# A change to a kernel

A Trainium2 kernel in Tile. Each change is traced through the code before it is run; then its result is given, and at the end why.

## The inputs

From the reference program:

~~~python
D_MODEL = 1024
BATCH = 1
SEQ = 512
DEPTH = 2
HEAD_DIM = 64
BLOCK = 128
A_HEADS = 8
A_KV = 2
WINDOW = 128
B_HEADS = 8
B_KV = 2
GRID_W = 64
C_WIDTH = 512
C_GROUPS = 4
C_GROUP_DIM = C_WIDTH // C_GROUPS
CHUNK = 128
N_BRANCH = 3
BRANCH_WIDTH = 512
ROPE_THETA = 10000.0
MEM_LEN = 256
X_HEADS = 4
X_HEAD_DIM = 128
X_WIDTH = X_HEADS * X_HEAD_DIM
D_FF = 2816
CONV_W = 3
ALPHA = (2 * DEPTH) ** 0.25
BETA = (8 * DEPTH) ** -0.25
LN_EPS = 1e-5
RMS_EPS = 1e-6
A_Q_W = A_HEADS * HEAD_DIM
A_KV_W = A_KV * HEAD_DIM
B_Q_W = B_HEADS * HEAD_DIM
B_KV_W = B_KV * HEAD_DIM
IN_SIZES = (A_Q_W, A_KV_W, A_KV_W, B_Q_W, B_KV_W, B_KV_W, 2 * C_WIDTH, N_BRANCH * D_MODEL)
D_IN = sum(IN_SIZES)
kernel_name = "hybrid_gated_window_axial_gmlp_encoder"
_drawn_inputs = setup_inputs
def setup_inputs(seed: int = 0) -> dict:
    key = jax.random.key(seed)
    ks = jax.random.split(key, 26)
    def nrm(k, shape, scale):
        return jax.random.normal(k, shape, dtype=jnp.float32) * scale
    L = DEPTH
    return {
        "x": nrm(ks[0], (BATCH, SEQ, D_MODEL), 1.0),
        "mem": nrm(ks[1], (BATCH, MEM_LEN, D_MODEL), 1.0),
        "w_in": nrm(ks[2], (L, D_MODEL, D_IN), D_MODEL ** -0.5),
        "b_gate": nrm(ks[3], (L, N_BRANCH * D_MODEL), 0.1),
        "a_sink": nrm(ks[4], (L, A_HEADS), 1.0),
        "b_q_gain": 1.0 + nrm(ks[5], (L, HEAD_DIM), 0.02),
        "b_k_gain": 1.0 + nrm(ks[6], (L, HEAD_DIM), 0.02),
        "c_ln_g": 1.0 + nrm(ks[7], (L, C_WIDTH), 0.02),
        "c_ln_b": nrm(ks[8], (L, C_WIDTH), 0.02),
        "c_ws": nrm(ks[9], (L, C_GROUPS, CHUNK, CHUNK), CHUNK ** -0.5),
        "c_bs": 1.0 + nrm(ks[10], (L, C_GROUPS, CHUNK), 0.02),
        "w_branch": nrm(ks[11], (L, N_BRANCH, BRANCH_WIDTH, D_MODEL), BRANCH_WIDTH ** -0.5),
        "w_mix_out": nrm(ks[12], (L, D_MODEL, D_MODEL), BETA * D_MODEL ** -0.5),
        "ln1_g": 1.0 + nrm(ks[13], (L, D_MODEL), 0.02),
        "ln1_b": nrm(ks[14], (L, D_MODEL), 0.02),
        "x_wq": nrm(ks[15], (L, D_MODEL, X_WIDTH), D_MODEL ** -0.5),
        "x_wkv": nrm(ks[16], (L, D_MODEL, 2 * X_WIDTH), D_MODEL ** -0.5),
        "x_wo": nrm(ks[17], (L, X_WIDTH, D_MODEL), BETA * X_WIDTH ** -0.5),
        "ln2_g": 1.0 + nrm(ks[18], (L, D_MODEL), 0.02),
        "ln2_b": nrm(ks[19], (L, D_MODEL), 0.02),
        "f_w_up": nrm(ks[20], (L, D_MODEL, 2 * D_FF), D_MODEL ** -0.5),
        "f_conv_k": nrm(ks[21], (L, CONV_W, 2 * D_FF), CONV_W ** -0.5),
        "f_conv_b": nrm(ks[22], (L, 2 * D_FF), 0.02),
        "f_w_down": nrm(ks[23], (L, D_FF, D_MODEL), BETA * D_FF ** -0.5),
        "ln3_g": 1.0 + nrm(ks[24], (L, D_MODEL), 0.02),
        "ln3_b": nrm(ks[25], (L, D_MODEL), 0.02),
    }
def setup_inputs(seed=0):
    import zlib
    import numpy as np
    out = dict(_drawn_inputs(seed))
    spreads = {}
    factors = {'b_gate': 5.629,
     'a_sink': 32.198,
     'b_q_gain': 8.0,
     'b_k_gain': 8.0,
     'c_ln_g': 8.0,
     'c_ln_b': 21.757,
     'c_bs': 8.0,
     'f_conv_b': 6.126}
    for name, (base, spread) in spreads.items():
        noise = np.random.default_rng([zlib.crc32(name.encode()), seed]).standard_normal(out[name].shape)
        drawn = base * np.exp(spread * noise) if base else spread * noise
        out[name] = __import__('jax').numpy.asarray(drawn.astype(out[name].dtype))
    for name, factor in factors.items():
        out[name] = (out[name] * factor).astype(out[name].dtype)
    return out
~~~

## The kernel

This version passes the check below. Parts that the changes do not touch are left out, as marked.

~~~python
import math
from contextlib import ExitStack
import numpy as np
import concourse.bass as bass
import concourse.tile as tile
from concourse import mybir
from concourse._compat import with_exitstack
F32 = mybir.dt.float32
F32R = mybir.dt.float32r
AF = mybir.ActivationFunctionType
ALU = mybir.AluOpType
AX = mybir.AxisListType
P = 128
S = 512
NT = S // P
DM = 1024
KD = DM // P
NLAYER = 2
# ... lines 19 to 33 left out
def layer_chunks():
# ... lines 35 to 49 left out
    keys += [("down", c) for c in range(2 * NPAIR // 2)]
# ... lines 51 to 58 left out
class Step:
    def __init__(self, fn, chunks=(), urgent=False):
        self.fn = fn
        self.chunks = list(chunks)
        self.urgent = urgent
@with_exitstack
def encoder_kernel(ctx: ExitStack, tc: tile.TileContext, x_in, xt_in, mem_in, w_in, pp_in, ln_in, cln_in, ws_in, co_in, out):
# ... lines 66 to 68 left out
    wpool = ctx.enter_context(tc.tile_pool(name="wpool", bufs=N_WSLOT))
# ... lines 70 to 76 left out
    ps_t = ctx.enter_context(tc.tile_pool(name="ps_t", bufs=2, space=PSUM))
    X = {}
    xT = cpool.tile([P, NT, 2, KD, P], F32R, name="xT")
    dram = ctx.enter_context(tc.tile_pool(name="dram", bufs=1, space=bass.MemoryType.DRAM))
    x_keep = dram.tile([S, DM], F32, name="x_keep")
    rope = cpool.tile([P, 2, NT, 64], F32, name="rope")
    btab = cpool.tile([P, 4, NT, 64], F32, name="btab")
# ... lines 84 to 89 left out
    def acc_tile(n=512):
        return ps_acc.tile([P, 512], F32, tag="acc", name="acc")
    def pv_tile():
        return ps_pv.tile([P, 512], F32, tag="pv", name="pv")
    def s_tile():
        return ps_s.tile([P, 512], F32, tag="s", name="s")
    def t_tile(dt=F32):
        return ps_t.tile([P, 4, P], dt, tag="t", name="t")
    def big_tile(shape, dt, name):
        return big.tile(shape, dt, tag="big", name=name)
# ... lines 100 to 116 left out
        nc.tensor.matmul(ps, lhsT=lh, rhs=rh, start=first, stop=False)
        nc.tensor.matmul(ps, lhsT=lh, rhs=rl, start=False, stop=False)
        nc.tensor.matmul(ps, lhsT=ll, rhs=rh, start=False, stop=last)
# ... lines 120 to 131 left out
    class Weights:
# ... lines 133 to 138 left out
        def plan(self, steps):
            for i, st in enumerate(steps):
                for key in st.chunks:
                    if key not in self.pos:
                        self.pos[key] = len(self.order)
                        self.order.append(key)
                        self.raw_order += raws_of(key)
                        self.last.append(i)
                        self.first.append(i)
                    else:
                        self.last[self.pos[key]] = i
        def load(self):
            key = self.raw_order[self.nl]
            while self.nl >= self.freed + N_RAW:
                self.late.pop(0)()
            r = wpool.tile([P, 1024], F32, tag="raw", name="raw", bufs=N_RAW)
# ... lines 155 to 158 left out
        def split(self):
# ... lines 160 to 172 left out
            def finish():
                for sl, r in lo:
                    split_lo(t[:, 1, sl], r, t[:, 0, sl])
                for k in last_raws(key):
                    del self.raw[k]
                    self.done.add(k)
# ... lines 179 to 181 left out
            self.late.append(finish)
            self.tiles[j] = t
            self.ns += 1
        def finish_lo(self):
            while self.late:
                self.late.pop(0)()
        def split_sums(self, t, l, c):
# ... lines 189 to 194 left out
            elif i == 1:
                u = kv_p.tile([P, 512], F32, tag="k", name="usum")
                v.tensor_tensor(out=u, in0=ra[:, lo], in1=rb[:, lo], op=ALU.add)
                v.tensor_tensor(out=rb[:, lo], in0=rb[:, lo], in1=rb[:, hi], op=ALU.add)
                parts = [(hi, u), (lo, rb[:, lo])]
            elif i == 2:
                self.finish_lo()
                v.tensor_tensor(out=ra[:, lo], in0=ra[:, lo], in1=rb[:, lo], op=ALU.add)
                v.tensor_tensor(out=ra[:, hi], in0=ra[:, hi], in1=ra[:, lo], op=ALU.add)
# ... lines 204 to 216 left out
        def place(self, key):
            ap = self.apart_of(key)
            if ap is None:
                self.slots.append(self.ns)
                return wpool.tile([P, 2, 1024], F32R, tag="w", name="w")
            if ap[0] not in self.apart:
                self.apart[ap[0]] = big_tile([P, 2, 2, 1024], F32R, "wa")
# ... lines 224 to 232 left out
        def pump(self, step):
# ... lines 234 to 237 left out
            while self.late and (len(self.late) > new or self.first[self.nlo] <= step + 1):
                self.late.pop(0)()
# ... lines 240 to 261 left out
    def proj_fm(ps, key, hf=None):
        w = W.get(key, KD, P)
        ts = slice(0, NT) if hf is None else slice(2 * hf, 2 * hf + 2)
# ... lines 265 to 269 left out
    def xT_step(t):
        def fn():
            for i in range(2):
                pt = t_tile()
                for j in range(4):
                    k = 4 * i + j
                    nc.tensor.transpose(pt[:, j, :], X[0][:, t, k * P:(k + 1) * P], ident)
                evac_T(xT[:, t, 0, 4 * i:4 * i + 4, :], xT[:, t, 1, 4 * i:4 * i + 4, :], pt)
            pump()
        return Step(fn)
    ln_stats = {}
    def residual(t, half, ps):
        xs = X[0][:, t, half * 512:(half + 1) * 512]
        nc.vector.scalar_tensor_tensor(out=xs, in0=xs, scalar=ALPHA, in1=ps, op0=ALU.mult, op1=ALU.add)
# ... lines 284 to 286 left out
    def ln_finish(t, g, b):
        st = ln_stats.pop(t)
# ... lines 289 to 296 left out
        for hf in range(2):
            xt = X[0][:, t, hf * 512:hf * 512 + 512]
            nc.vector.scalar_tensor_tensor(out=xt, in0=xt, scalar=rs, in1=b[hf], op0=ALU.mult, op1=ALU.add)
    def bcast_row(dst, src):
        nc.scalar.dma_start(out=dst, in_=src)
    def load_ln(l, i, tiles=None):
# ... lines 303 to 316 left out
            if nb == 1:
                nc.vector.tensor_tensor(out=o4[:, :, 0, s, :], in0=s4[:, :, 0, 1 - s, :],
                                        in1=n4[:, 0, s, :][:, None, :].to_broadcast([P, nh, w]), op=ALU.mult)
            else:
                nc.vector.tensor_tensor(out=o4[:, :, :, s, :], in0=s4[:, :, :, 1 - s, :],
                                        in1=n4[:, :, s, :][:, None, :, :].to_broadcast([P, nh, nb, w]), op=ALU.mult)
# ... lines 323 to 334 stand in the diff
        last_layer = l == NLAYER - 1
        def params():
            dma = nc.sync if l == 0 else nc.scalar
            dma.dma_start(out=pp, in_=pp_in[l])
            act(hbias, pp[:, PP_GATE:PP_GATE + 24], AF.Copy, scale=0.5)
            cl = kv_p.tile([P, 2, 512], F32, tag="k", name="cln")
            dma.dma_start(out=cl[:, 0, :], in_=cln_in[l, 0].partition_broadcast(P))
            dma.dma_start(out=cl[:, 1, :], in_=cln_in[l, 1].partition_broadcast(P))
            R["cln"] = cl
            wr = p_tile(name="wsraw")
            dma.dma_start(out=wr, in_=ws_in[l])
            ws = kv_p.tile([P, 2, 4, P], F32R, tag="v", name="ws", bufs=2)
            wr3 = wr.rearrange("p (g i) -> p g i", g=4)
# ... lines 348 to 356 stand in the diff
            b4 = base.rearrange("p (c t d) -> p c t d", c=2, t=NT)
            for i in range(4):
                g = pp[:, PP_GAIN + i * 64:PP_GAIN + (i + 1) * 64]
                nc.gpsimd.tensor_tensor(out=btab[:, i], in0=b4[:, i % 2],
# ... lines 361 to 366 stand in the diff
                g = p_tile(name="gv")
                act(g, ps, AF.Gelu)
                st, mv = sm(6, "bn6"), sm(2, "mv")
                nc.vector.bn_stats(out=st, in_=g)
                nc.vector.bn_aggr(out=mv, in_=st)
                ve = sm(1, "ve")
# ... lines 373 to 376 left out
                nc.vector.scalar_tensor_tensor(out=g, in0=g, scalar=rs, in1=R["cln"][:, 1, :],
                                               op0=ALU.mult, op1=ALU.add)
                vc = R["vc"]
                split_hi(vc[:, 0, t, :], g)
                split_lo(vc[:, 1, t, :], g, vc[:, 0, t, :])
            return Step(fn, [K("v", c) for c in range(4)])
        def u_step(t):
            def fn():
                ps = acc_tile()
                proj_tm(ps, [K("u", c) for c in range(4)], 2, 512, t)
                pump()
                act(R["u"][:, t, :], ps, AF.Gelu)
            return Step(fn, [K("u", c) for c in range(4)])
        def sg_step(g):
            def fn():
                ps = pv_tile()
                ws, vc, u = R["ws"], R["vc"], R["u"]
                cs = slice(g * P, (g + 1) * P)
                mm3(ps, ws[:, 0, g, :], ws[:, 1, g, :], vc[:, 0, :, cs], vc[:, 1, :, cs], True, True)
                nc.vector.scalar_tensor_tensor(
                    out=u[:, :, cs], in0=ps.rearrange("p (n c) -> p n c", n=NT),
                    scalar=pp[:, PP_BS + g:PP_BS + g + 1], in1=u[:, :, cs], op0=ALU.add, op1=ALU.mult)
            return Step(fn)
        def tc_step(g):
            def fn():
                if g == 0:
                    R["C"] = big_tile([P, 2, 4, 512], F32R, "brC")
                pt = t_tile()
                for n in range(NT):
                    nc.tensor.transpose(pt[:, n, :], R["u"][:, n, g * P:(g + 1) * P], ident)
                p2 = pt.rearrange("p n c -> p (n c)")
                evac_T(R["C"][:, 0, g, :], R["C"][:, 1, g, :], p2)
                pump()
            return Step(fn)
        def q_step(nm, t):
            chunks = [K(nm + "q", c) for c in range(4)]
            def fn():
                if t == 0:
                    R["qs"] = big_tile([P, NT, 8, 128], F32R, "qs")
                ps = acc_tile()
                proj_tm(ps, chunks, 2, 512, t)
# ... lines 418 to 421 left out
                if nm == "a":
                    rope_rot(t1, t2, s3, rope[:, 0, t, :], rope[:, 1, t, :], 8, 32)
                    nc.gpsimd.tensor_tensor(out=t1, in0=t1, in1=t2, op=ALU.add)
                else:
                    rs = rms(s3, p_tile((P, 8, 64), name="rtn"), 8)
                    rope_rot(t1, t2, s3, btab[:, 0, t, :], btab[:, 1, t, :], 8, 16)
                    nc.gpsimd.tensor_tensor(out=t1, in0=t1, in1=t2, op=ALU.add)
# ... lines 429 to 432 left out
            return Step(fn, chunks)
        def rms(src, tmp, nh):
            act(tmp, src, AF.Square)
            ss = sm(nh, "ss%d" % nh)
            nc.vector.tensor_reduce(out=ss, in_=tmp, axis=AX.X, op=ALU.add)
            nc.vector.tensor_scalar(out=ss, in0=ss, scalar1=1.0 / 64, scalar2=RMS_EPS, op0=ALU.mult, op1=ALU.add)
            return rstd_of(ss, nh, "rs%d" % nh)[:, :, None].to_broadcast([P, nh, 64])
        def qT_step(nm, t):
            def fn():
                if t == 0:
                    R["Q"] = big_tile([P, 8, S], F32R, "Q")
                for i in range(2):
                    pt = t_tile(F32R)
                    for j in range(4):
                        nc.tensor.transpose(pt[:, j, :], R["qs"][:, t, 4 * i + j, :], ident_r)
                    dst = R["Q"][:, 4 * i:4 * i + 4, t * P:(t + 1) * P]
                    if i == 0:
                        split_hi(dst, pt.bitcast(F32))
                    else:
                        nc.vector.tensor_copy(dst, pt.bitcast(F32))
                pump()
            return Step(fn)
        def kv_step(nm, t):
            chunks = [K(nm + "kv", c) for c in range(2)]
            def fn():
                if t == 0:
                    R["V"] = kv_p.tile([P, NT, 2, 128], F32R, tag="v", name="V", bufs=2)
                acc = acc_tile()
                ps = acc[:, 0:256]
                proj_tm(ps, chunks, 4, 256, t)
# ... lines 463 to 470 left out
                if nm == "a":
                    rope_rot(t1, t2, s3, rope[:, 0, t, :], rope[:, 1, t, :], 2, 32)
                    nc.vector.tensor_tensor(out=t1, in0=t1, in1=t2, op=ALU.add)
                else:
                    rs = rms(s3, tk[:, 2], 2)
                    rope_rot(t1, t2, s3, btab[:, 2, t, :], btab[:, 3, t, :], 2, 16)
                    nc.vector.tensor_tensor(out=t1, in0=t1, in1=t2, op=ALU.add)
# ... lines 478 to 483 left out
            return Step(fn, chunks)
        def kT_step(t):
            def fn():
                if t == 0:
                    R["Kt"] = kv_p.tile([P, 4, S], F32R, tag="k", name="Kt")
                ks = R.pop(("ks", t))
                pt = t_tile(F32R)
                for i in range(4):
                    nc.tensor.transpose(pt[:, i, :], ks[:, i // 2, i % 2].rearrange("p a d -> p (a d)"), ident_r)
                nc.vector.tensor_copy(R["Kt"][:, :, t * P:(t + 1) * P], pt.bitcast(F32))
                pump()
            return Step(fn)
        def a_keys(q):
            return max(0, q - 1), min(NT - 1, q + 1)
        def aS_step(u):
            def fn():
# ... lines 500 to 503 left out
                for qi in range(2):
# ... lines 505 to 514 left out
                    nc.vector.tensor_tensor_reduce(out=pm, in0=ps, in1=mask[:, m0:m0 + w], op0=ALU.add, op1=ALU.max,
                                                   scale=1.0, scalar=-3e38, accum_out=mx[:, qi:qi + 1])
                    pr_t.append(pm)
                sink = pp[:, PP_SINK + h:PP_SINK + h + 1]
                nm = sm(2, "nm")
                nc.vector.tensor_scalar(out=nm, in0=mx, scalar1=sink, scalar2=-1.0, op0=ALU.max, op1=ALU.mult)
                es, ss = sm(2, "es"), sm(2, "ssum")
                for qi in range(2):
                    act(pr_t[qi], pr_t[qi], AF.Exp, bias=nm[:, qi:qi + 1], accum_out=ss[:, qi:qi + 1])
                act(es, nm, AF.Exp, bias=sink)
                nc.vector.tensor_tensor(out=ss, in0=ss, in1=es, op=ALU.add)
                rs = sm(2, "rsm")
                nc.vector.reciprocal(rs, ss)
                for qi in range(2):
                    nc.gpsimd.tensor_scalar(out=pr_t[qi], in0=pr_t[qi], scalar1=rs[:, qi:qi + 1], scalar2=0.0,
                                            op0=ALU.mult, op1=ALU.add)
                R["P", u] = pr_t
            return Step(fn, urgent=True)
        def aT_step(u):
            def fn():
                if u == 0:
                    R["PT"] = big_tile([P, 2, 10, P], F32R, "PTa")
                PT = R["PT"]
                pr = u % 2
                pr_t = R.pop(("P", u))
                for qi in range(2):
                    q = 2 * pr + qi
                    k0, k1 = a_keys(q)
                    nb = k1 - k0 + 1
                    pt = t_tile()
                    for i in range(nb):
                        nc.tensor.transpose(pt[:, i, :], pr_t[qi][:, i * P:(i + 1) * P], ident)
                    b0 = (0, 1, 4, 7)[q]
                    sl = slice(b0, b0 + 2 * nb - 1, 2)
                    evac_T(PT[:, 0, sl, :], PT[:, 1, sl, :], pt[:, 0:nb, :])
            return Step(fn, urgent=True)
        def evac_pv(nm, h, ps):
            b = 64 * (h % 2)
            if h == 0:
                R[nm] = big_tile([P, 2, 4, 512], F32R, "br" + nm)
# ... lines 555 to 558 left out
            nc.vector.tensor_tensor(out=o[b:b + 64, :], in0=ps[0:64, :], in1=o[b:b + 64, :], op=ALU.add)
            if h % 2 == 1:
                br = R[nm]
                evac_T(br[:, 0, h // 2, :], br[:, 1, h // 2, :], o)
        def aPV_step(h):
            def fn():
                ps = pv_tile()
                PT = R["PT"]
                base = (0, 2, 5, 8)
                n = 0
                for kt in range(NT):
                    q0, q1 = a_keys(kt)
                    nq = q1 - q0 + 1
                    for hl in range(2):
                        nc.tensor.matmul(ps[:, q0 * P:(q1 + 1) * P], lhsT=R["V"][:, kt, h // 4, :],
                                         rhs=PT[:, hl, base[kt]:base[kt] + nq, :],
                                         start=n == 0, stop=n == 7, skip_group_check=True)
                        n += 1
                evac_pv("A", h, ps)
            return Step(fn, urgent=True)
        def bS_step(u):
            def fn():
                h, pr = u // 2, u % 2
                kv = h // 4
                nm, ss = sm(2, "nm"), sm(2, "ssum")
                pr_t = []
                for qi in range(2):
# ... lines 586 to 590 left out
                    nc.vector.tensor_reduce(out=nm[:, qi:qi + 1], in_=ps, axis=AX.X, op=ALU.max, negate=True)
                    pm = pm_slot(2 * u + qi)
                    act(pm, ps, AF.Exp, bias=nm[:, qi:qi + 1], accum_out=ss[:, qi:qi + 1])
                    pr_t.append(pm)
                rs = sm(2, "rsm")
                nc.vector.reciprocal(rs, ss)
                for qi in range(2):
                    nc.gpsimd.tensor_scalar(out=pr_t[qi], in0=pr_t[qi], scalar1=rs[:, qi:qi + 1], scalar2=0.0,
                                            op0=ALU.mult, op1=ALU.add)
                R["P", u] = pr_t
            return Step(fn, urgent=True)
        def bT_step(u):
            def fn():
                if u == 0:
                    R["PT"] = big_tile([P, 2, 2, NT, 256], F32R, "PTb")
                PT = R["PT"][:, u % 2]
                pr_t = R.pop(("P", u))
                for qi in range(2):
                    pt = t_tile()
                    for i in range(NT):
                        nc.tensor.transpose(pt[:, i, :], pr_t[qi][:, i * P:(i + 1) * P], ident)
                    sl = slice(qi * P, (qi + 1) * P)
                    evac_T(PT[:, 0, :, sl], PT[:, 1, :, sl], pt)
            return Step(fn, urgent=True)
        def bPV_step(u):
            def fn():
                h, pr = u // 2, u % 2
                if pr == 0:
                    R["pv"] = pv_tile()
                ps = R["pv"][:, pr * 256:(pr + 1) * 256]
                PT = R["PT"][:, u % 2]
                for kt in range(NT):
                    for hl in range(2):
                        nc.tensor.matmul(ps, lhsT=R["V"][:, kt, h // 4, :], rhs=PT[:, hl, kt, :],
                                         start=kt == 0 and hl == 0, stop=kt == NT - 1 and hl == 1,
                                         skip_group_check=True)
                if pr == 1:
                    evac_pv("B", h, R.pop("pv"))
            return Step(fn, urgent=True)
        def ring():
            if "ring" not in R:
                R["ring"] = big_tile([P, 8, 512], F32, "ring")
# ... lines 633 to 637 left out
        def gate_step(n, m):
            i = n * 8 + m
            def fn():
                ps = acc_tile()
                proj_fm(ps, K("gate", i))
                pump()
                tg = tg_slot(n, m)
                act(tg, ps, AF.Tanh, bias=hbias[:, i:i + 1], scale=0.5)
                R["tg", n, m] = tg
            return Step(fn, [K("gate", i)])
        def br_step(n, m, stage):
            key = K("br", n * 4 + m // 2)
            def fn():
                ps = acc_tile()
# ... lines 652 to 657 left out
                tg = R.pop(("tg", n, m))
                if stage == 0:
                    if m == 0:
                        R["mg"] = big_tile([P, KD, S], F32, "mg")
                    nc.vector.scalar_tensor_tensor(out=R["mg"][:, m, :], in0=tg, scalar=1.0, in1=ps,
                                                   op0=ALU.add, op1=ALU.mult)
                    return
                mg = R["mg"][:, m, :]
                nc.vector.scalar_tensor_tensor(out=tg, in0=tg, scalar=1.0, in1=ps, op0=ALU.add, op1=ALU.mult)
                nc.gpsimd.tensor_tensor(out=mg, in0=mg, in1=tg, op=ALU.add)
                if stage == 2:
                    if m == 0:
                        R["mh"] = big_tile([P, KD, S], F32R, "mh")
                        R["ml"] = big_tile([P, KD, S], F32R, "ml")
                    split_hi(R["mh"][:, m, :], mg, scale=0.5)
                    split_lo(R["ml"][:, m, :], mg, R["mh"][:, m, :], scale=0.5)
            return Step(fn, [key])
        def load_x():
            X[0] = big_tile([P, NT, DM], F32, "x")
            src = x_in if l == 0 else x_keep
            for t in range(NT):
                nc.scalar.dma_start(out=X[0][:, t, :], in_=src[t * P:(t + 1) * P, :])
        def fillers(n, stage):
            f = []
            for m in range(8):
                f.append(gate_step(n, m))
                f.append(br_step(n, m, stage))
            return f
        def mix_step(half, t):
            chunks = [K("mix", half * 4 + c) for c in range(4)]
            def fn():
                if half == 0 and t == 0:
                    R["ln"] = load_ln(l, 0)
                ps = acc_tile()
                sl = slice(t * P, (t + 1) * P)
                for k in range(KD):
                    w = W.get(chunks[k // 2], 2, 512)
                    mm3(ps, R["mh"][:, k, sl], R["ml"][:, k, sl], w[:, 0, k % 2, :], w[:, 1, k % 2, :],
                        k == 0, k == KD - 1)
                pump()
                residual(t, half, ps)
                if half == 1:
                    ln_finish(t, *R["ln"])
            return Step(fn, chunks)
        def memT_step():
            def fn():
                R["memT"] = big_tile([P, 2, KD, NMEM], F32R, "memT")
                R["mkv"] = big_tile([P, 2, 2, 1024], F32R, "mkv")
                mr = kv_p.tile([P, KD, NMEM], F32, tag="k", name="memr")
                nc.scalar.dma_start(out=mr, in_=mem_in)
                for i in range(2):
                    sl = slice(4 * i, 4 * i + 4)
                    evac_T(R["memT"][:, 0, sl, :], R["memT"][:, 1, sl, :], mr[:, sl, :])
                pump()
            return Step(fn)
        def mk_step(h):
            key = K("mk", h)
            def fn():
                acc = acc_tile()
                ps = acc[:, 0:NMEM]
                w = W.get(key, KD, P)
                for k in range(KD):
                    mm3(ps, w[:, 0, k, :], w[:, 1, k, :], R["memT"][:, 0, k, :], R["memT"][:, 1, k, :],
                        k == 0, k == KD - 1)
                pump()
                mk = R["mkv"][:, 0].rearrange("p s (h m) -> p s h m", h=4)
                evac_T(mk[:, 0, h, :], mk[:, 1, h, :], ps)
            return Step(fn, [key])
        def mv_step(kt):
            chunks = [K("mv", c) for c in range(4)]
            def fn():
                ps = acc_tile()
                sl = slice(kt * P, (kt + 1) * P)
                for k in range(KD):
                    w = W.get(chunks[k // 2], 2, 512)
                    mm3(ps, R["memT"][:, 0, k, sl], R["memT"][:, 1, k, sl], w[:, 0, k % 2, :], w[:, 1, k % 2, :],
                        k == 0, k == KD - 1)
                pump()
                mv = R["mkv"][:, 1].rearrange("p s (t d) -> p s t d", t=2)
                evac_T(mv[:, 0, kt, :], mv[:, 1, kt, :], ps)
            return Step(fn, chunks)
        def wq_step(h, hf=None):
            key = K("wq", h)
            def fn():
                if h == 0 and hf != 1:
                    R["qT"] = big_tile([P, 2, 4, S], F32R, "qT")
                if hf != 1:
                    R["wqp", h] = acc_tile()
                ps = R["wqp", h]
                if hf is None:
                    proj_fm(ps, key)
                else:
                    proj_fm(ps[:, hf * 256:(hf + 1) * 256], key, hf)
                pump()
                if hf == 0:
                    return
                qT = R["qT"]
                split_hi(qT[:, 0, h, :], ps, scale=XSCALE)
                split_lo(qT[:, 1, h, :], ps, qT[:, 0, h, :], scale=XSCALE)
            return Step(fn, [key])
        def xS_step(h):
            def fn():
                qT = R["qT"]
                mk = R["mkv"][:, 0].rearrange("p s (h m) -> p s h m", h=4)
                nm, ss = sm(4, "nm4"), sm(4, "ss4")
                pr_t = []
                for i in range(2):
# ... lines 765 to 772 left out
                    nc.vector.tensor_reduce(out=nm[:, 2 * i:2 * i + 2], in_=ps, axis=AX.X, op=ALU.max, negate=True)
                    pm = p_tile((P, 2, NMEM), name="pmx")
                    for qi in range(2):
                        q = 2 * i + qi
                        act(pm[:, qi, :], ps[:, qi, :], AF.Exp, bias=nm[:, q:q + 1], accum_out=ss[:, q:q + 1])
                    pr_t.append(pm)
                rs = sm(4, "rs4")
                nc.vector.reciprocal(rs, ss)
                for q in range(4):
                    pm = pr_t[q // 2][:, q % 2, :]
                    nc.gpsimd.tensor_scalar(out=pm, in0=pm, scalar1=rs[:, q:q + 1], scalar2=0.0,
                                            op0=ALU.mult, op1=ALU.add)
                R["PX", h] = pr_t
                pump()
            return Step(fn)
        def xT_att_step(h):
            def fn():
                if h % 2 == 0:
                    R["PTx", h // 2] = big_tile([P, 2, 2, 2, S], F32R, "PTx")
                PT = R["PTx", h // 2][:, h % 2]
                pr_t = R.pop(("PX", h))
                for i in range(2):
                    pt = t_tile().rearrange("p (k q) c -> p k q c", k=2)
                    for qi in range(2):
                        for kt in range(2):
                            nc.tensor.transpose(pt[:, kt, qi, :], pr_t[i][:, qi, kt * P:(kt + 1) * P], ident)
                    p3 = pt.rearrange("p k q c -> p k (q c)")
                    sl = slice(i * 256, (i + 1) * 256)
                    evac_T(PT[:, 0, :, sl], PT[:, 1, :, sl], p3)
                pump()
            return Step(fn)
        def xPV_step(h):
            def fn():
                if h == 0:
                    R["oT"] = big_tile([P, 2, 4, S], F32R, "oT")
                ps = pv_tile() if h % 3 == 0 else s_tile()
                mv = R["mkv"][:, 1].rearrange("p s (t d) -> p s t d", t=2)
                PT = R["PTx", h // 2][:, h % 2]
                cs = slice(h * P, (h + 1) * P)
                for kt in range(2):
                    mm3(ps, mv[:, 0, kt, cs], mv[:, 1, kt, cs], PT[:, 0, kt, :], PT[:, 1, kt, :], kt == 0, kt == 1)
# ... lines 814 to 825 stand in the diff
                    w = W.get(chunks[half * 2 + k // 2], 2, 512)
# ... lines 827 to 836 stand in the diff
            return R["g", j // 8][:, j % 8, :]
        def gs_view(k):
            if k < 4:
                i, tl = k, "gs0"
            elif k < 12:
                return gs_xT(k - 4)
            else:
                i, tl = (k - 12) % 4, "gs%d" % (1 + (k - 12) // 4)
            if tl not in R:
                R[tl] = big_tile([P, 4, 2, S], F32R, "gs")
# ... lines 847 to 853 left out
        def conv(i, ps):
# ... lines 855 to 857 left out
            nc.vector.scalar_tensor_tensor(out=c[:, 1:S], in0=ps[:, 0:S - 1], scalar=kk(0), in1=c[:, 1:S],
                                           op0=ALU.mult, op1=ALU.add)
            nc.vector.scalar_tensor_tensor(out=c[:, 0:S - 1], in0=ps[:, 1:S], scalar=kk(2), in1=c[:, 0:S - 1],
                                           op0=ALU.mult, op1=ALU.add)
            return c
        def up_post(j, part, ps):
# ... lines 864 to 867 left out
            else:
                c = conv(NPAIR + j, ps)
                ca = R.pop(("ca", j))
                nc.vector.tensor_tensor(out=g_view(j), in0=ca, in1=c, op=ALU.mult)
        def xf():
            if "xf" not in R:
                R["xf"] = big_tile([P, KD, S], F32, "xf")
            return R["xf"]
        def xf_step(t):
            def fn():
                in_order(nc.vector.tensor_tensor(out=xf()[:, :, t * P:(t + 1) * P], in0=xT[:, t, 0].bitcast(F32),
                                                 in1=xT[:, t, 1].bitcast(F32), op=ALU.add))
            return Step(fn)
        def sums_step(i):
            def fn():
                f = R["xf"]
                a11, a12, a21, a22 = [f[:, 4 * k:4 * k + 4, 256 * s:256 * s + 256] for s in range(2) for k in range(2)]
                if i == 0:
                    R["S31"] = big_tile([P, 2, 2, 4, 256], F32R, "S31")
                    R["S24"] = big_tile([P, 2, 2, 4, 256], F32R, "S24")
                o, x, y, op, nm = [(a22, a21, a22, ALU.subtract, "S31"), (a21, a11, a21, ALU.subtract, "S31"),
                                   (a11, a22, a11, ALU.subtract, "S24"), (a12, a12, a11, ALU.add, "S24")][i]
                in_order(nc.vector.tensor_tensor(out=o, in0=x, in1=y, op=op))
                v = R[nm][:, (1, 0, 0, 1)[i]]
                split_hi(v[:, 0], o)
                split_lo(v[:, 1], o, v[:, 0])
                if i == 3:
                    R.pop("xf")
            return Step(fn)
        def up7_steps(j):
            def key(i):
                return K("us", j * US_PARTS + i)
            def plain(sh, kh):
                return lambda s, k: xT[:, 2 * sh:2 * sh + 2, s, 4 * kh + k, :]
            def summed(nm, i):
                return lambda s, k: R[nm][:, i, s, k, :]
# ... lines 904 to 912 left out
            def s0():
                R["p7", j] = acc_tile(), t_tile().rearrange("p a b -> p (a b)")
# ... lines 915 to 919 left out
                nc.vector.tensor_tensor(out=h[:, 0, lo], in0=ab[:, hi], in1=h[:, 0, lo], op=ALU.add)
# ... lines 921 to 935 left out
            def s3():
                (ab, cd), h = R.pop(("p7", j)), R.pop(("h7", j))
                product(cd[:, hi], 3, 0, summed("S24", 1), False, True)
                nc.vector.tensor_tensor(out=h[:, 0, hi], in0=cd[:, lo], in1=h[:, 1, lo], op=ALU.add)
# ... lines 940 to 943 left out
            return [Step(fn, [key(i)]) for i, fn in enumerate((s0, s1, s2, s3))]
        def up_half_step(j, part, hf):
            key = K("up", part * NPAIR + j)
            def fn():
                if hf == 0:
                    R["uph", j, part] = pv_tile() if (j, part) == (0, 0) else acc_tile()
                ps = R["uph", j, part]
                proj_fm(ps[:, hf * 256:(hf + 1) * 256], key, hf)
                pump()
                if hf == 1:
                    up_post(j, part, R.pop(("uph", j, part)))
            return Step(fn, [key])
        def up_step(j, part):
            key = K("up", part * NPAIR + j)
            def fn():
                ps = acc_tile()
                proj_fm(ps, key)
                pump()
                up_post(j, part, ps)
            return Step(fn, [key])
        def down_mm(half, c, t, ps):
            w = W.get(K("down", half * 11 + c), 2, 512)
# ... lines 966 to 970 left out
        NTAIL = 4
        def down_k_step(half, c):
            def fn():
                if c == 0:
                    if half == 0:
                        R["dn", 0] = [s_tile(), s_tile(), pv_tile(), acc_tile()]
                        gt = kv_p.tile([P, DM], F32, tag="v", name="ln3g", bufs=2)
# ... lines 978 to 985 stand in the diff
                for t in range(NT):
                    down_mm(half, c, t, R["dn", half][t])
                pump()
                if half == 0 and c == 10:
                    for t in range(NT):
                        residual(t, 0, R["dn", 0][t])
            return Step(fn, [K("down", half * 11 + c)])
        def down_t_step(t):
            cs = range(11 - NTAIL, 11)
            def fn():
# ... lines 996 to 1001 stand in the diff
                    nc.scalar.dma_start(out=x_keep[t * P:(t + 1) * P, :], in_=X[0][:, t, :])
                else:
# ... lines 1004 to 1010 stand in the diff
            for t in range(NT):
                st(v_step(t))
        else:
            st(v_step(0))
# ... lines 1015 to 1020 stand in the diff
            st(u_step(t))
        add(btables)
        for t in range(NT):
            st(q_step("a", t))
            if t < 2:
# ... lines 1026 to 1032 left out
        fC, fA, fB = fillers(2, 0), fillers(0, 1), fillers(1, 2)
        for nm, fl in (("a", fC), ("b", fA)):
            if nm == "b":
# ... lines 1036 to 1044 left out
            for t in range(NT):
                st(kv_step(nm, t))
                if t == 0:
                    st(qT_step(nm, 3))
                else:
                    st(kT_step(t - 1))
            st(fl.pop(0))
# ... lines 1052 to 1059 stand in the diff
                if nm == "a" and u >= 3 and u % 2 == 1:
                    st(aPV_step((u - 3) // 2))
                if nm == "b" and u >= 2:
                    st(bPV_step(u - 2))
                if u >= 1:
                    st(T_(u - 1))
            for f in fl:
                st(f)
        gB = [f for f in fB[0::2]]
        pB = [f for f in fB[1::2]]
        fB = [gB[2]]
        for m in range(8):
            fB.append(pB[m])
            if m + 3 < 8:
                fB.append(gB[m + 3])
        st(gB[0])
        st(bPV_step(14))
# ... lines 1077 to 1086 stand in the diff
            st(f)
        for t in range(NT):
            if t == 0:
                st(memT_step())
            st(mix_step(0, t))
        st(mix_step(1, 0))
        st(mix_step(1, 1))
        st(mix_step(1, 2))
        st(xT_step(0))
        st(mix_step(1, 3))
        st(xT_step(1))
        st(mk_step(0))
        st(mk_step(1))
        st(xT_step(2))
# ... lines 1101 to 1104 left out
        st(xT_step(3))
# ... lines 1106 to 1115 left out
        st(xS_step(3))
        st(mv_step(1))
        st(xT_att_step(2))
        W.open[l, "up"] = len(steps)
        st(xPV_step(0))
        st(xT_att_step(3))
# ... lines 1122 to 1140 stand in the diff
        for i in range(4):
            st(up_step(2 + i // 2, i % 2))
            st(sums_step(i))
        between = [up_step(j, part) for j in range(4, NPAIR - 1) if j not in SEVEN for part in range(2)]
        for j in SEVEN:
            s7 = up7_steps(j)
            for s_ in s7[:1] + between[:1] + s7[1:]:
                st(s_)
            between = between[1:]
        st(up_step(NPAIR - 1, 0))
        add(lambda: [gs_make(k) for k in range(2)])
        st(up_step(NPAIR - 1, 1))
# ... lines 1153 to 1168 stand in the diff
    with tc.manual_schedule(engines={mybir.EngineType.SP}):
        idle = p_tile(name="idle")
        nc.vector.memset(idle, 0.0)
        zero, ps = idle.bitcast(mybir.dt.bfloat16), s_tile()
        for _ in range(N_IDLE):
            nc.tensor.matmul(ps, lhsT=zero[:, 0:P], rhs=zero[:, 0:512], start=True, stop=True)
        nc.vector.memset(mhalf, -0.5)
        xr = big_tile([P, NT, DM], F32, "xraw")
# ... lines 1177 to 1185 left out
        for t in range(1, NT):
# ... lines 1187 to 1191 left out
        load_xt(NT - 1)
        split_xt(NT - 1)
# ... lines 1194 to 1196 left out
        nc.sync.dma_start(out=rope, in_=co_in[:, CO_ROPE:CO_ROPE + 512].rearrange("p (c t d) -> p c t d", c=2, t=NT))
# ... lines 1198 to 1206 left out
def _pack_weights(d):
# ... lines 1208 to 1215 left out
    for l in range(NLAYER):
# ... lines 1217 to 1239 left out
        put("down", np.concatenate([tm(w, 0, 512, 2), tm(w, 512, 512, 2)]))
# ... lines 1241 to 1253 left out
def _constants():
# ... lines 1255 to 1265 left out
    tabs = np.stack([a.reshape(NT, P, 64).transpose(1, 0, 2) for a in (ca, sa, cb, sb)], 1)
# ... lines 1267 to 1271 left out
def kernel(**inputs):
# ... lines 1273 to 1276 left out
    ins = {
        "x": np.ascontiguousarray(d["x"].reshape(S, DM)),
        "xt": np.ascontiguousarray(d["x"].reshape(NT, P, KD, P).transpose(0, 3, 2, 1)).reshape(NT, P, DM),
# ... lines 1280 to 1289 left out
    for name, a in ins.items():
        arrays[f"in_{name}_dram"] = a
        args.append(nc.dram_tensor(f"in_{name}_dram", a.shape, mybir.dt.from_np(a.dtype), kind="ExternalInput").ap())
    args.append(nc.dram_tensor("out_0_dram", (S, DM), F32, kind="ExternalOutput").ap())
# ... lines 1294 to 1297 left out
~~~

## The check

Each version is built for the chip and then run in the instruction-level simulator with its race detector on. The run must end, and the outputs must be finite and agree with the reference within bounds. A version can fail by a data race, a semaphore race, a deadlock, NaN or inf, wrong values, a read of memory that it has not written, or a refusal by the build. The simulator fills memory that was never written with NaN and refuses most reads of bytes that still belong to an earlier tile. Tile gives a tile its slot at its first write; tiles of one tag take their slots in the order in which the code first writes them, while other ready work may be reordered; a deadlock over slots is found when the kernel is built. The race detector takes semaphore waits and drains, with what follows from them, as order. Queue order serves between TensorE's matmuls and transposes, except in the row-tile case below; on another engine it does not order a compute instruction's write after an earlier compute instruction's read, whatever the distance. It also counts as data races, when nothing orders them, two engines on one PSUM bank and 32-partition quadrant, reads included; two matmuls from different row tiles of one tiling mode into one bank and quadrant; and two Pool instructions in which different Q7 cores both read or both write the same 16 partitions, the cores being counted from each operand's start partition. A wait on an engine's compute instruction covers its earlier compute instructions. Most reads of SBUF or PSUM bytes last written under another tensor's name are refused, padding included.

## Change 1, to the kernel above

~~~diff
--- before.py
+++ after.py
@@ -323,12 +323,13 @@
     steps = []
     def add(fn, chunks=()):
         steps.append(Step(fn, chunks))
-    pe_order = []
-    def pe_in_order():
-        pe_order.append(tc.manual_schedule(engines={mybir.EngineType.PE}))
-        pe_order[-1].__enter__()
-    def pe_free():
-        pe_order.pop().__exit__(None, None, None)
+    ordered, hooks = [], {}
+    def in_order_from_here():
+        ET = mybir.EngineType
+        ordered.append(tc.manual_schedule(engines={ET.PE, ET.DVE, ET.Activation}))
+        ordered[-1].__enter__()
+    def free_from_here():
+        ordered.pop().__exit__(None, None, None)
     def layer(l):
         K = lambda kind, c: (l, kind, c)
         R = {}
@@ -348,9 +349,10 @@
             split_hi(ws[:, 0], wr3)
             split_lo(ws[:, 1], wr3, ws[:, 0])
             R["ws"] = ws
-            R["vc"] = big_tile([P, 2, NT, 512], F32R, "vc")
-            R["u"] = big_tile([P, NT, 512], F32, "u")
-        add(params)
+        if l == 0:
+            add(params)
+        else:
+            hooks["params", l] = params
         def btables():
             base = p_tile(name="ropeb")
             nc.scalar.dma_start(out=base, in_=co_in[:, CO_ROPE + 512:CO_ROPE + 1024])
@@ -361,6 +363,9 @@
                                         in1=g[:, None, :].to_broadcast([P, NT, 64]), op=ALU.mult)
         def v_step(t):
             def fn():
+                if t == 0:
+                    R["vc"] = big_tile([P, 2, NT, 512], F32R, "vc")
+                    R["u"] = big_tile([P, NT, 512], F32, "u")
                 ps = acc_tile()
                 proj_tm(ps, [K("v", c) for c in range(4)], 2, 512, t)
                 pump()
@@ -814,12 +819,12 @@
                 evac_T(R["oT"][:, 0, h, :], R["oT"][:, 1, h, :], ps)
                 pump()
             return Step(fn)
-        def wo_step(t):
+        def wo_mm_step(t):
             chunks = [K("wo", c) for c in range(4)]
             def fn():
                 if t == 0:
                     R["ln"] = load_ln(l, 1)
-                ps = [acc_tile(), acc_tile()]
+                ps = R["wops", t] = [acc_tile() if (2 * t + i) % 4 else pv_tile() for i in range(2)]
                 sl = slice(t * P, (t + 1) * P)
                 oT = R["oT"]
                 for half, k in [(0, 0), (0, 1), (0, 2), (1, 0), (1, 1), (1, 2), (0, 3), (1, 3)]:
@@ -827,10 +832,14 @@
                     mm3(ps[half], oT[:, 0, k, sl], oT[:, 1, k, sl], w[:, 0, k % 2, :], w[:, 1, k % 2, :],
                         k == 0, k == 3)
                 pump()
+            return Step(fn, chunks)
+        def wo_ln_step(t):
+            def fn():
+                ps = R.pop(("wops", t))
                 for half in range(2):
                     residual(t, half, ps[half])
                 ln_finish(t, *R["ln"])
-            return Step(fn, chunks)
+            return Step(fn)
         def g_view(j):
             if ("g", j // 8) not in R:
                 R["g", j // 8] = big_tile([P, 8, S], F32, "g")
@@ -978,8 +987,8 @@
                         bt = [p_tile(name="ln3b") for _ in range(2)]
                         R["ln"] = load_ln(l, 2, ([gt[:, :512], gt[:, 512:]], bt))
                     else:
-                        R["dn", 1] = [acc_tile() for _ in range(2)] + [
-                            t_tile().rearrange("p a b -> p (a b)") for _ in range(2)]
+                        R["dn", 1] = [t_tile().rearrange("p a b -> p (a b)") for _ in range(2)] + [
+                            acc_tile() for _ in range(2)]
                 if half == 0:
                     for k in range(2 * c + 2, min(2 * c + 4, NPAIR)):
                         gs_make(k)
@@ -996,6 +1005,9 @@
                 for c in cs:
                     down_mm(1, c, t, R["dn", 1][t])
                 pump()
+            return Step(fn, [K("down", 11 + c) for c in cs])
+        def down_ln_step(t):
+            def fn():
                 residual(t, 1, R["dn", 1][t])
                 ln_finish(t, *R["ln"])
                 if not last_layer:
@@ -1004,7 +1016,7 @@
                     for hf in range(2):
                         sl = slice(hf * 512, hf * 512 + 512)
                         nc.sync.dma_start(out=out[t * P:(t + 1) * P, sl], in_=X[0][:, t, sl])
-            return Step(fn, [K("down", 11 + c) for c in cs])
+            return Step(fn)
         def st(s):
             steps.append(s)
         if l == 0:
@@ -1015,6 +1027,7 @@
             st(xT_step(2))
             st(v_step(1))
             st(xT_step(3))
+            add(free_from_here)
             st(v_step(2))
             st(v_step(3))
         for t in range(NT):
@@ -1052,8 +1065,6 @@
             st(kT_step(3))
             S_, T_ = (aS_step, aT_step) if nm == "a" else (bS_step, bT_step)
             for u in range(16):
-                if nm == "b" and u == 14:
-                    add(pe_in_order)
                 st(S_(u))
                 if fl:
                     st(fl.pop(0))
@@ -1077,10 +1088,7 @@
         st(bT_step(15))
         st(gB[1])
         st(bPV_step(15))
-        for f in fB[:2]:
-            st(f)
-        add(pe_free)
-        for f in fB[2:6]:
+        for f in fB[:6]:
             st(f)
         add(load_x)
         for f in fB[6:]:
@@ -1122,19 +1130,24 @@
         st(xPV_step(1))
         st(xPV_step(2))
         st(xPV_step(3))
-        st(wo_step(0))
-        st(wo_step(1))
-        st(wo_step(2))
+        add(in_order_from_here)
+        for t in range(3):
+            st(wo_mm_step(t))
+            if t < 2:
+                st(wo_ln_step(t))
         st(xT_step(0))
-        st(wo_step(3))
         st(xT_step(1))
+        st(wo_ln_step(2))
+        st(wo_mm_step(3))
+        st(wo_ln_step(3))
         first = [(0, 0), (0, 1), (1, 0), (1, 1)]
         for i, (j, part) in enumerate(first):
             st(up_half_step(j, part, 0))
             if i == 1:
                 st(xT_step(2))
+        st(xT_step(3))
+        add(free_from_here)
         W.hold[l] = len(steps)
-        st(xT_step(3))
         for t, (j, part) in enumerate(first):
             st(up_half_step(j, part, 1))
             st(xf_step(t))
@@ -1153,16 +1166,25 @@
         for c in range(11):
             st(down_k_step(0, c))
         W.open[l + 1, "v"] = len(steps)
+        if not last_layer:
+            add(lambda: hooks["params", l + 1]())
         for c in range(11 - NTAIL):
             st(down_k_step(1, c))
-        st(down_t_step(0))
-        st(down_t_step(1))
-        st(down_t_step(2))
-        if not last_layer:
+        if last_layer:
+            for t in range(NT):
+                st(down_t_step(t))
+                st(down_ln_step(t))
+        else:
+            add(in_order_from_here)
+            for t in range(3):
+                st(down_t_step(t))
+                if t < 2:
+                    st(down_ln_step(t))
             st(xT_step(0))
-        st(down_t_step(3))
-        if not last_layer:
             st(xT_step(1))
+            st(down_ln_step(2))
+            st(down_t_step(3))
+            st(down_ln_step(3))
     for l in range(NLAYER):
         layer(l)
     W.plan(steps)
~~~

### Trace

1. Hunks in order.
   - Helpers: `pe_in_order`/`pe_free` give way to `in_order_from_here`/`free_from_here` (PE, DVE, Activation), with `ordered` and `hooks`.
   - `params`: a step in layer 0, stored in `hooks` for layer 1; `vc` and `u` (tag "big") move to `v_step(0)`.
   - `wo_step` splits into `wo_mm_step` and `wo_ln_step`; some PSUM comes from "pv".
   - `R["dn", 1]`: "t" tiles now serve t = 0, 1 and "acc" tiles t = 2, 3.
   - `down_t_step` splits; `down_ln_step` takes residual, LN and output DMA.
   - Layer 1 start: `free_from_here` after `xT_step(3)`.
   - PE ordering around b's u = 14 goes.
   - Cross-attention tail: ordered region, steps reordered, `W.hold` after `xT_step(3)`.
   - Down tail: hook call before `down_k_step(1, 0)`, ordered region, reorder.

2. Are the ordered regions balanced? Layer 0 opens before `wo_mm_step(0)` and closes before `W.hold`. It opens again before `down_t_step(0)` under `else` of `if last_layer`, and layer 1's `else` branch closes it after `xT_step(3)`. Layer 1 opens and closes at wo; its down tail takes the `if last_layer` side and opens nothing. The list goes 1, 0, 1, 0, 1, 0, so every pop has an entry.

3. Does the hook exist when called? `layer(0)` and `layer(1)` both build steps before `W.plan(steps)`; the lambda runs later, as a step. `hooks["params", 1]` is set by `layer(1)`, and `l` is a parameter of `layer`, so the lambda sees 0 and asks for key 1. `params` writes layer 1's own `R`, from which `v_step` and `sg_step` read `cln` and `ws`.

4. Does the early `params` overwrite values layer 0 still needs? It writes `pp` and `hbias`. Printed layer-0 readers are the sink, gains, `PP_BS` and gate bias, all in attention, mixing or branches; the body of `conv` that binds `kk` is left out, but its calls are in `up_post`, before down. After the hook come `down_mm`, `residual`, `ln_finish` with gains from `load_ln`, and `xT_step(0)` and `(1)`, which do not read `pp`. No later layer-0 step needs the old `pp`, and Tile orders the DMA after the earlier readers.

5. Do slots suffice for `params`? Tag "v" has `bufs=2`: `ln3g` is live from `down_k_step(0, 0)` to `down_ln_step(3)`, and `ws` takes the other. The earlier occupants, layer 0's `ws`, `V` and `h7` tiles, had their last readers before `down_k_step(0, 0)`. The next "v" tile is `V` in layer 1's `kv_step`, after `ln3g`'s last reader. Tag "k" gets `cln`; `usum` and `memr` are finished, and `Kt` comes after `v_step(3)`. `wsraw` takes a p slot beside two `ln3b` tiles; that pool's size is left out, but no printed tile is held beside them at that point.

6. What PSUM does wo use? The "acc", "pv" and "s" counts are left out. Usage elsewhere reads as 3 acc, 1 pv, 2 s and 2 t, eight banks: `R["dn", 0]` and `R["dn", 1]` together take 2 s, 1 pv, 3 acc, 2 t, and the four `up_half_step` tiles are 1 pv and 3 acc. Formula `(2 * t + i) % 4`: t=0 gives 0, 1: pv, acc; t=1 gives 2, 3: acc, acc; t=2 gives 0, 1: pv, acc; t=3 gives 2, 3: acc, acc.

7. Can strict order close a cycle there? Order: mm0, ln0, mm1, ln1, mm2, xT0, xT1, ln2, mm3, ln3. mm0 and mm1 need 1 pv and 3 acc. mm2 needs the pv and one acc, freed by ln0, earlier on DVE. mm3 needs two acc; ln0 and ln1 freed three and mm2 took one, so two remain. `up_half_step(0, 0, 0)` takes pv after ln2, and the other three take acc after ln2 and ln3. Every release precedes its request in code, so PE never waits for something behind its own wait.

8. Do the wo data reads have writers? `R["wops", t]` is set in mm and popped once in ln; mm2's waits for ln2, three steps on. `xT_step(0)` and `(1)` follow ln0 and ln1, `xT_step(2)` follows ln2 and `xT_step(3)` follows ln3. `up_half_step(..., 0)` reads token tiles 0 and 1 only (`slice(2 * hf, 2 * hf + 2)`); the second halves come after `xT_step(3)`. `load_ln` runs at t = 0, before every `ln_finish`.

9. Down tail, layer 0: dt0, dl0, dt1, dl1, dt2, xT0, xT1, dl2, dt3, dl3. `xT_step` needs two "t" tiles, and these are `R["dn", 1][0]` and `[1]`. With the swap dl0 and dl1 release them before xT0; under the old assignment xT0 would have wanted banks that t = 2 and 3 still held. The swap fits the strict order. The rearranged "t" tile is [128, 512], as `residual` expects.

10. `gs_view` puts k = 4 to 11 into `xT` through `gs_xT`. Does `xT_step(1)`, now ahead of dt3, destroy down operands? Tail chunks are c = 7 to 10. `gs_make` makes two k per chunk (2c+2, 2c+3, one ahead), so chunk c uses k = 2c, 2c+1, that is 14 to 21. Those lie in `gs1` to `gs3`, not `xT`. Chunks 2 to 5, which use `xT`, are in `down_k_step(1, c)`, c = 0 to 6, all earlier. No operand is overwritten.

11. Does layer 1 begin safely? `v_step(0)` takes an acc tile, writes `vc` and reads `xT[:, 0]`. `u` is made in `v_step(0)` and used in `u_step`, later. `X[0]` stays layer 0's until `load_x`, so `xT_step(2)` and `(3)` there transpose rows finished by dl2 and dl3. `x_keep` rows are written by the Activation DMA in dl and read in `load_x`; it is a DRAM tile, which Tile tracks.

12. Does the weight pump stall in strict order? The `pump` body is mostly left out. `pump()` in mm and dt steps comes after that step's matmuls. Chunk lists stay on the steps that multiply, so `W.plan` gives correct first and last indices with the extra steps. A gap could arise, unless the left-out main loop pumps too: the lo halves are finished for `first <= step + 1`, while an ln step without a pump of its own now sits between mm3 and `up_half_step(0, 0, 0)`. The base has the same pattern: `up_step(NPAIR - 1, 0)`, then an `add` without pump, then `up_step(NPAIR - 1, 1)` with a new chunk; what `W.get` and the main loop do is left out, so this cannot be settled further.

13. Could a split inside the wo region wait for `oT`'s "big" slot, which only mm3 frees, while PE waits for DVE? That would be a cycle. `big`'s count is left out; at wo the printed live tiles are `X` and `oT` beside weight tiles, since `mh`, `ml`, `memT`, `mkv`, `qT` and `PTx` have had their last readers. Slots look free, so the cycle is only a residual possibility.

14. Removal of the PE order at u = 14: it carried no data dependency; Tile's waits remain, and the earlier iterations already ran free. New operands are legal: the DVE reads one PSUM input per residual, matmul outputs fill one bank, and GpSimd gains no PSUM access.

15. Weighing. No certain fault appears. The possible failures left are the gap of step 12 and a slot cycle through the unseen pump (step 13), a deadlock at build. The riskiest new access is `xT_step(0)` taking "t" banks within the strict order, closed by `R["dn", 1] = [t_tile()...` with `down_ln_step(0)` and `(1)` ahead of it. The forecast is a pass.

Verdict before the run: it passes the check (chance of passing: 77 in 100).

### Result

The version passed the check.

## Why change 1 passed

A near version deadlocked:

~~~text
DeadlockException: Deadlock detected!
Tile raw_8154 (needed by I-8155, InstDMACopy from kernel.py::156) is waiting for a slot of tag 'raw' (without tag= or offset=, a tile's tag is its name) of pool 'wpool' (bufs=4); all of that tag's slots are held by raw_7942, raw_7944, raw_7973, raw_8146.
Tile t_8075 (needed by I-8076, InstMatmult from kernel.py::276) is waiting for a slot of tag 't' (without tag= or offset=, a tile's tag is its name) of pool 'ps_t' (bufs=2); all of that tag's slots are held by t_7752, t_7753.
If the tiles on a line above must be live at the same time, raise bufs= for their tag or give some of them another tag.
[cut]
~~~

From that version to this one:

~~~diff
--- before.py
+++ after.py
@@ -988,6 +988,6 @@
                         R["ln"] = load_ln(l, 2, ([gt[:, :512], gt[:, 512:]], bt))
                     else:
-                        R["dn", 1] = [acc_tile() for _ in range(2)] + [
-                            t_tile().rearrange("p a b -> p (a b)") for _ in range(2)]
+                        R["dn", 1] = [t_tile().rearrange("p a b -> p (a b)") for _ in range(2)] + [
+                            acc_tile() for _ in range(2)]
                 if half == 0:
                     for k in range(2 * c + 2, min(2 * c + 4, NPAIR)):
~~~

The riskiest place is the layer-0 down tail inside `in_order_from_here`, which holds PE, DVE and Activation to code order. There `xT_step(0)` comes after `down_ln_step(1)` and before `down_ln_step(2)`, and it takes "t" tiles from `ps_t`, which has `bufs=2`. Both slots belong to `R["dn", 1]`.

The line that keeps it right is `R["dn", 1] = [t_tile().rearrange("p a b -> p (a b)") for _ in range(2)] + [`. The "t" tiles serve t = 0 and 1, and their last readers, `residual(0, 1, ...)` and `residual(1, 1, ...)`, stand ahead of `xT_step(0)`.

In the near version they served t = 2 and 3. The transpose needed a slot still held for `down_ln_step(2)` and for `down_t_step(3)` with `down_ln_step(3)`, all later in the fixed order. The message shows this: `t_8075`, needed by the matmult I-8076, waits while `t_7752` and `t_7753` hold the tag. Those two are likely the `R["dn", 1]` pair. The waiting 'raw' tile is likely a consequence, since the two versions differ only in this assignment.

The rule comes from the code's slot count and fixed order, and the message confirms it. The build stopped the near version, so nothing reached a chip.

The trace in hindsight. The forecast was right. Step 9 decided it: it names the two "t" tiles, the release by dl0 and dl1 before xT0, and the old assignment's failure.

Step 10's arithmetic holds: by k = 2c, 2c+1 chunks 2 to 5 use k = 4 to 11, which `gs_view` sends to `gs_xT`, and k = 14 to 21 lie in `gs1` to `gs3`. 

Steps 5, 6, 12 and 13 leaned on left-out pool sizes or the unseen pump. The pass settles that no slot cycle arises there.

To carry over. When a region is put into fixed engine order, check for each tile first written inside it that its tag has a free slot at that point, or a holder whose last reader stands earlier in that order.
